# A change to a kernel

A Trainium2 kernel in Tile. Each change is traced through the code before it is run; then its result is given, and at the end why.

## The inputs

From the reference program:

~~~python
D_MODEL = 1024
BATCH = 1
SEQ = 1024
DEPTH = 1
HEAD_DIM = 64
D_MIX = D_MODEL
GDN_HEADS = (D_MIX // 2) // HEAD_DIM
GDN_WIDTH = GDN_HEADS * HEAD_DIM
SWA_Q_HEADS = (D_MIX - GDN_WIDTH) // HEAD_DIM
SWA_KV_HEADS = 2
SWA_GROUP = SWA_Q_HEADS // SWA_KV_HEADS
SWA_WIDTH = SWA_Q_HEADS * HEAD_DIM
SWA_KV_WIDTH = SWA_KV_HEADS * HEAD_DIM
WINDOW = 128
CONV_WIDTH = 4
CHUNK = 64
D_FF = ((8 * D_MODEL // 3 + 255) // 256) * 256
PROJ_WIDTH = 4 * GDN_WIDTH + 2 * GDN_HEADS + SWA_WIDTH + 2 * SWA_KV_WIDTH
EPS = 1e-6
kernel_name = 'hymba_gdn_swa_adaln'
_drawn_inputs = setup_inputs
def setup_inputs(seed: int = 0) -> dict:
    key = jax.random.key(seed)
    ks = jax.random.split(key, 20)
    f32 = jnp.float32
    nrm = lambda k, shape, scale: jax.random.normal(k, shape, f32) * scale
    gain = lambda k, shape: 1.0 + 0.1 * jax.random.normal(k, shape, f32)
    a_init = jax.random.uniform(ks[6], (DEPTH, GDN_HEADS), f32, 1.0, 16.0)
    dt = jnp.exp(jax.random.uniform(ks[7], (DEPTH, GDN_HEADS), f32, np.log(1e-3), np.log(1e-1)))
    return {
        'x': nrm(ks[0], (BATCH, SEQ, D_MODEL), 1.0),
        'c': nrm(ks[1], (BATCH, D_MODEL), 1.0),
        'w_ada': nrm(ks[2], (DEPTH, D_MODEL, 6 * D_MODEL), D_MODEL ** -0.5),
        'b_ada': nrm(ks[3], (DEPTH, 6 * D_MODEL), 0.1),
        'norm1_w': gain(ks[4], (DEPTH, D_MODEL)),
        'w_in': nrm(ks[5], (DEPTH, D_MODEL, PROJ_WIDTH), D_MODEL ** -0.5),
        'conv_w': nrm(ks[8], (DEPTH, CONV_WIDTH, 1, 3 * GDN_WIDTH), CONV_WIDTH ** -0.5),
        'a_log': jnp.log(a_init),
        'dt_bias': dt + jnp.log(-jnp.expm1(-dt)),
        'gdn_norm_w': gain(ks[9], (DEPTH, HEAD_DIM)),
        'q_norm_w': gain(ks[10], (DEPTH, HEAD_DIM)),
        'k_norm_w': gain(ks[11], (DEPTH, HEAD_DIM)),
        'sinks': nrm(ks[12], (DEPTH, SWA_Q_HEADS), 1.0),
        'w_out': nrm(ks[13], (DEPTH, D_MIX, D_MODEL), D_MIX ** -0.5),
        'norm2_w': gain(ks[14], (DEPTH, D_MODEL)),
        'w_gate': nrm(ks[15], (DEPTH, D_MODEL, D_FF), D_MODEL ** -0.5),
        'w_up': nrm(ks[16], (DEPTH, D_MODEL, D_FF), D_MODEL ** -0.5),
        'w_down': nrm(ks[17], (DEPTH, D_FF, D_MODEL), D_FF ** -0.5),
    }
def setup_inputs(seed=0):
    import zlib
    import numpy as np
    out = dict(_drawn_inputs(seed))
    spreads = {}
    factors = {'q_norm_w': 5.361, 'k_norm_w': 5.981, 'sinks': 26.984}
    for name, (base, spread) in spreads.items():
        noise = np.random.default_rng([zlib.crc32(name.encode()), seed]).standard_normal(out[name].shape)
        drawn = base * np.exp(spread * noise) if base else spread * noise
        out[name] = __import__('jax').numpy.asarray(drawn.astype(out[name].dtype))
    for name, factor in factors.items():
        out[name] = (out[name] * factor).astype(out[name].dtype)
    return out
~~~

## The kernel

This version passes the check below. Parts that the changes do not touch are left out, as marked.

~~~python
from contextlib import ExitStack
import concourse.bass as bass
import concourse.tile as tile
from concourse import mybir
from concourse.masks import make_identity
from concourse._compat import with_exitstack
F32 = mybir.dt.float32
F32R = mybir.dt.float32r
BF16 = mybir.dt.bfloat16
I32 = mybir.dt.int32
AF = mybir.ActivationFunctionType
ALU = mybir.AluOpType
AX = mybir.AxisListType
PSUM = bass.MemoryType.PSUM
P = 128
T = 1024
TH = 512
D = 1024
KT = D // P
H = 8
HD = 64
# ... lines 22 to 29 stand in the diff
NSK = 272
@with_exitstack
def tile_hybrid_layer(
    ctx: ExitStack,
# ... lines 34 to 45 left out
):
    nc = tc.nc
    pe, dve, act, pool, sp = nc.tensor, nc.vector, nc.scalar, nc.gpsimd, nc.sync
    cp = ctx.enter_context(tc.tile_pool(name="cp", bufs=1))
    wp = ctx.enter_context(tc.tile_pool(name="wp", bufs=2))
    p8 = ctx.enter_context(tc.tile_pool(name="p8", bufs=4))
    p16 = ctx.enter_context(tc.tile_pool(name="p16", bufs=4))
# ... lines 53 to 55 left out
    def t4(name, shape=(P, T), tag=None, dt=F32):
        if tag is None:
            return p4.tile(list(shape), dt, tag="s4", name=name)
        return p4.tile(list(shape), dt, tag="s4" + tag, name=name, bufs=2)
    def t2(name):
# ... lines 61 to 67 stand in the diff
            cnt["sm"] += 1
        return bank(f"q{q}", name)
    def dbank(name, tags=("u", "sw"), key="dense"):
        t = tags[cnt[key] % len(tags)]
        cnt[key] += 1
        return bank(t, name)
    def r(ap):
        return ap.bitcast(F32R)
    def bc(ap, shape):
        return ap.broadcast_to(list(shape))
    def half(hf):
        return slice(hf * TH, hf * TH + TH)
    ctx.enter_context(tc.manual_schedule(engines={mybir.EngineType.PE}))
    ident = cp.tile([P, P], F32, name="ident")
# ... lines 82 to 88 left out
    tribd = cp.tile([P, P], F32, name="tribd")
    pool.affine_select(out=tribd, in_=onesbd, compare_op=ALU.is_ge, fill=0.0, base=0,
                       pattern=[[1, P]], channel_multiplier=-1)
    cmask = cp.tile([P, HD], F32, name="cmask")
    pool.memset(cmask, 0.0)
# ... lines 94 to 105 stand in the diff
    sp.dma_start(out=sml, in_=small)
    load_x(0)
    rv = cp.tile([P, 24], F32, name="rv")
    sp.dma_start(out=rv, in_=rowvec.partition_broadcast(P))
    o = 0
    b_ada = sml[:, o:o + 48]; o += 48
    n1w = sml[:, o:o + 8]; o += 8
    n2w = sml[:, o:o + 8]; o += 8
# ... lines 114 to 118 left out
    alog_r = rv[:, 0:8]
    dtb_r = rv[:, 8:16]
    sink_r = rv[:, 16:24]
    def rsqrt(out, x, n, name):
        tmp = cp.tile([P, 3, 32], F32, tag="rsq", name=f"rsq_{name}", bufs=2)
        y, t, hx = (tmp[:, i, 0:n] for i in range(3))
        dve.tensor_scalar(out=y.bitcast(I32), in0=x.bitcast(I32), scalar1=-0.5, scalar2=1597463007.0,
                          op0=ALU.mult, op1=ALU.add)
        dve.tensor_scalar(out=hx, in0=x, scalar1=-0.5, scalar2=None, op0=ALU.mult)
# ... lines 128 to 143 stand in the diff
    def mm3(out, lhs, rhs, first, last):
        pe.matmul(out, lhsT=r(lhs[0]), rhs=r(rhs[0]), start=first, stop=False)
        pe.matmul(out, lhsT=r(lhs[0]), rhs=r(rhs[1]), start=False, stop=False)
        pe.matmul(out, lhsT=r(lhs[1]), rhs=r(rhs[0]), start=False, stop=last)
    def wpart(w, k):
        return w[0][:, k], w[1][:, k]
    def unit(ps, w, rhs, nk=KT):
# ... lines 151 to 154 left out
    def run(gen):
        for _ in gen:
            pass
    modc = cp.tile([P, 48], F32, name="modc")
    a1 = cp.tile([P, KT], F32, name="a1")
    a2 = cp.tile([P, KT], F32, name="a2")
# ... lines 161 to 163 left out
    for g in range(2):
        ps = sm(f"ps_c{g}")
        for i in range(4):
            pe.transpose(out=ps[:, i * P:(i + 1) * P], in_=bc(c_col[:, 4 * g + i:4 * g + i + 1], (P, P)), identity=ident)
        act.activation(out=cb[:, half(g)], in_=ps, func=AF.Copy)
# ... lines 169 to 175 stand in the diff
                                     accum_out=modc[:, u:u + 1])
# ... lines 177 to 194 stand in the diff
        for i in range(4):
            pe.transpose(out=pr[:, i * P:(i + 1) * P], in_=bc(rs[:, i:i + 1], (P, P)), identity=ident)
# ... lines 197 to 215 stand in the diff
            pe.matmul(ps[:, i:i + 1], lhsT=ssum[:, i * P:(i + 1) * P], rhs=ones1, start=True, stop=True)
        rs = rstd(ps, f"n1_{hf}")
        yield
        rows[hf] = rstd_row(rs, f"n1_{hf}", q)
# ... lines 220 to 236 stand in the diff
        tk = slice((i % 4) * P, (i % 4) * P + P)
        mm3(ps[:, 0:NSK], (hi[:, tk], lo[:, tk]), (wk_hi[:, k], wk_lo[:, k]), k == 0, k == KT - 1)
    def skv_out(ps, i):
        act.activation(out=abt[:, i], in_=ps[:, 256:272], func=AF.Copy)
        act.activation(out=ktok[:, i], in_=ps[:, 0:128], func=AF.Copy)
# ... lines 242 to 274 left out
    ZD = tc.dram_tile([4, P, T], F32, name="ZD")
    def gate_evac(p, hf, ps):
        z = t2(f"z{p}_{hf}")
        act.activation(out=z, in_=ps, func=AF.Silu)
        sp.dma_start(out=ZD[p, :, half(hf)], in_=z)
    qss = {}
    def wquery_evac(p, hf, ps):
        if hf == 0:
            qss[p] = t4(f"qs{p}", tag="c")
# ... lines 284 to 303 stand in the diff
    w8 = p8.tile([P, 2, KT, P], F32, tag="s8", name="w_s2")
    w4 = [t4(f"w_s3{x}", (P, KT, P)) for x in "hl"]
    ktok = t4("ktok", (P, NB, P))
    vs = t4("vs", (P, NB, P))
    ps_u = [bank(t, f"ps_{kind}{p}_0") for t, (kind, p) in zip(("u", "sw", "u", "sw"), START)]
    ps_s = [sm(f"ps_skv{i}", i) for i in range(3)]
    def start_mm(u, k):
        if u < 4:
            mm3(ps_u[u], wpart(wg[u], k), h_hl(0)(k), k == 0, k == KT - 1)
# ... lines 313 to 357 stand in the diff
            skv_mm(ps, i, k)
            if k < KT - 1:
                yield
        skv_out(ps, i)
        yield
    def chain(*gens):
        for g in gens:
            yield from g
    def tok(name):
        return cp.tile([P, H, NB], F32, name=name)
# ... lines 368 to 373 left out
    def token_gen():
        tsc = t4("tsc", (P, 16, H, NB), tag="a")
        xa, eb, ab, ue, ss_, s2, lp, gt = (tsc[:, n] for n in range(8))
        ealog = tsc[:, 8, :, 0]
        grow = tsc[:, 10:14].rearrange("p a h b -> p (a h b)").rearrange("p (a t) -> p a t", a=2)
        dve.tensor_tensor(out=xa, in0=abt[:, :, 0:8].rearrange("p b h -> p h b"),
                          in1=bc(dtb_r.unsqueeze(2), (P, H, NB)), op=ALU.add)
# ... lines 381 to 388 stand in the diff
        dve.reciprocal(out=ss_, in_=ss_)
        dve.tensor_tensor(out=ss_, in0=ss_, in1=ue, op=ALU.mult)
        dve.tensor_tensor(out=s2, in0=ss_, in1=ss_, op=ALU.mult)
        dve.tensor_scalar(out=lp, in0=s2, scalar1=1.0 / 17.0, scalar2=None, op0=ALU.mult)
# ... lines 393 to 419 left out
        sp.dma_start(out=Rd, in_=drow[64:128])
# ... lines 421 to 424 left out
    def load_row(q, p, name):
        row = t4(name, tag="e")
        for j in range(2):
            sp.dma_start(out=row[j * 64:j * 64 + 64], in_=Rv[q, 2 * p + j].partition_broadcast(64))
        return row
    AQ = tc.dram_tile([H, NB, P, 2, HD], F32, name="AQ")
    KD = tc.dram_tile([NB, P, 512], F32, name="KD")
# ... lines 432 to 439 stand in the diff
                pe.transpose(out=ps[:, i * P:(i + 1) * P], in_=src(4 * g + i), identity=ident)
            sq = t2(f"sq_{name}{g}")
# ... lines 442 to 449 stand in the diff
        for g in range(2):
            ps = sm(f"psr_{name}{g}", q[g])
            for i in range(4):
                pe.transpose(out=ps[:, i * P:(i + 1) * P], in_=wide[:, 4 * g + i].rearrange("p j d -> p (j d)"),
                             identity=ident)
# ... lines 455 to 457 left out
    def pair_stats(p):
        kn = kns[p]
        ee = ees[p] = t4(f"ee{p}", (P, 2, NB, HD), tag="a")
        for par in range(2):
            sp.dma_start(out=ee[par * 64:par * 64 + 64],
                         in_=Rv[2, 2 * p:2 * p + 2].rearrange("j (b c) -> (j b) c", c=P)[:, par * 64:par * 64 + 64]
                         .partition_broadcast(64))
        pool.tensor_tensor(out=ee, in0=ee, in1=bc(gtok[:, 2 * p:2 * p + 2].unsqueeze(3), (P, 2, NB, HD)), op=ALU.subtract)
        eef = ee.rearrange("p j b c -> p (j b) c")
# ... lines 467 to 473 stand in the diff
        rsqrt(rn.rearrange("p a b -> p (a b)"), st.rearrange("p a b -> p (a b)"), 32, f"g{p}")
        for j in range(2):
# ... lines 476 to 487 stand in the diff
        scale_rows(kn, rn[:, 0:2], f"k{p}")
        nb_row = load_row(0, p, f"nbrow{p}")
        s8 = lambda ap: ap.rearrange("p (b s c) -> p b s c", b=NB, s=2)
        dve.tensor_tensor(out=kq[p].rearrange("p b (s c) -> p b s c", s=4)[:, :, 0:4:3], in0=s8(kn), in1=s8(nb_row),
                          op=ALU.mult)
    def pair_products(p):
        kn, kb, ee = kns.pop(p), kq.pop(p), ees.pop(p)
# ... lines 495 to 514 left out
        sp.dma_start(out=KQ[:, :, p].rearrange("b s x -> s b x"), in_=kb)
# ... lines 516 to 524 left out
    def solve():
        lanes = [t4(f"lanes{g}", (P, 32, 32), tag="e") for g in range(2)]
        AQv = AQ.rearrange("h b (par g r) x c -> par g (h b) r x c", par=2, g=2)
        for g in range(2):
            for par in range(2):
                sp.dma_start(out=lanes[g][par * 64:par * 64 + 64], in_=AQv[par, g][:, :, par, g * 32:(g + 1) * 32])
# ... lines 531 to 542 stand in the diff
        dve.tensor_copy(out=xn_, in_=lanes[0].rearrange("p a b -> p b a"))
        for g in range(2):
            sp.dma_start(out=XT[:, g], in_=lanes[g])
        sp.dma_start(out=XN, in_=xn_)
    def value_gen(p):
        vt = vts.pop(p)
        bv = t4(f"bv{p}", (P, NB, 2, HD), tag="b")
        for g in range(2):
            pt = sm(f"pt_v{p}{g}")
            for i in range(4):
                b = 4 * g + i
                pe.transpose(out=pt[:, i * P:(i + 1) * P], in_=vt[:, b * P:(b + 1) * P], identity=ident)
            dve.tensor_tensor(out=bv[:, 4 * g:4 * g + 4], in0=pt.rearrange("p (b j d) -> p b j d", b=4, j=2),
                              in1=bc(beta[:, 2 * p:2 * p + 2, 4 * g:4 * g + 4].rearrange("p j b -> p b j").unsqueeze(3),
                                     (P, 4, 2, HD)), op=ALU.mult)
        sp.dma_start(out=BV[:, :, p * P:(p + 1) * P].rearrange("b s x -> s b x"), in_=bv.rearrange("p b j d -> p b (j d)"))
        yield
# ... lines 560 to 562 left out
    def key_gen():
# ... lines 564 to 572 left out
        for v in range(2):
            ks.append(p8.tile([P, 2, T], F32, tag="s8", name=f"ks{v}"))
# ... lines 575 to 579 left out
            for g in range(2):
                ps = sm(f"ps_kd{v}{g}")
                for i in range(4):
                    b = 4 * g + i
                    pe.transpose(out=ps[:, i * P:(i + 1) * P],
                                 in_=kdp[:, b].rearrange("p u d -> p (u d)"), identity=ident)
                act.activation(out=r(ks[v][:, 0, half(g)]), in_=ps, func=AF.Copy, scale=wqk)
                dve.scalar_tensor_tensor(out=r(ks[v][:, 1, half(g)]), in0=ps, scalar=wqk, in1=ks[v][:, 0, half(g)],
                                         op0=ALU.mult, op1=ALU.subtract)
# ... lines 589 to 628 stand in the diff
        st = cp.tile([P, 2, NB], F32, tag="stq", name=f"stq{p}", bufs=2)
        tok_sumsq(lambda b: q[:, b * P:(b + 1) * P], st, f"sq{p}", (2, 3))
        for j in range(2):
            dve.tensor_scalar(out=st[:, j], in0=st[:, j], scalar1=HD * EPS, scalar2=SLOPE(2 * p + j) ** 2,
                              op0=ALU.add, op1=ALU.mult)
        rn = cp.tile([P, 2, NB], F32, tag="rnq_", name=f"rnq{p}", bufs=2)
        rsqrt(rn.rearrange("p a b -> p (a b)"), st.rearrange("p a b -> p (a b)"), 16, f"s{p}")
        yield
        scale_rows(q, rn, f"s{p}", (2, 3))
        qh, ql = (t4(f"q{x}{p}", tag="d") for x in "hl")
        act.activation(out=r(qh), in_=q, func=AF.Copy)
        pool.tensor_tensor(out=r(ql), in0=q, in1=qh, op=ALU.subtract)
        pool.dma_start(out=QS[0, p], in_=r(qh))
        pool.dma_start(out=QS[1, p], in_=r(ql))
        yield
# ... lines 644 to 648 left out
    pool.affine_select(out=base, in_=base, compare_op=ALU.is_ge, fill=NEG, base=P, pattern=[[-1, 256]], channel_multiplier=1)
    pool.affine_select(out=base, in_=base, compare_op=ALU.is_gt, fill=NEG, base=0, pattern=[[1, 256]], channel_multiplier=-1)
    slopes = cp.tile([P, H], F32, name="slopes")
# ... lines 652 to 657 stand in the diff
            mixed[grp, hf] = p16.tile([P, 4, 2, TH], F32, tag="s16", name=f"mix{grp}_{hf}")
        return mixed[grp, hf]
    def put_mixed(grp, b, src, eng):
# ... lines 661 to 677 left out
        sp.dma_start(out=aqb, in_=AQ[:, b].rearrange("h p x c -> p h x c"))
# ... lines 679 to 685 left out
        ps = sm(f"psm{b}", 2)
# ... lines 687 to 697 left out
        ps = sm(f"psn{b}", 2)
# ... lines 699 to 711 left out
    def scan_chunk(c):
        b, par = c // 2, c % 2
        if par == 0:
            kvq = p8.tile([P, 4, 512], F32, tag="s8", name=f"kvq{b}")
            sp.dma_start(out=kvq[:, 0], in_=KD[b])
            sp.dma_start(out=kvq[:, 1], in_=BV[b])
            kqb = kvq[:, 2:4].rearrange("p a (i x) -> p (a i) x", i=2)
            sp.dma_start(out=kqb, in_=KQ[b])
            zon = t4(f"zon{b}", (P, 2, 4, P), tag="e")
            sp.dma_start(out=zon[:, 0], in_=ZD[:, :, b * P:(b + 1) * P].rearrange("q p t -> p q t"))
            blk[b] = kvq, kqb, zon, sm(f"po{b}", 0)
        aqb, tx = mg[b]
        kv, kqb, zon, po = blk[b]
        on = zon[:, 1].rearrange("p a t -> p (a t)")
        rs = slice(par * 64, par * 64 + 64)
        os_ = slice(64 - par * 64, 128 - par * 64)
        s0, s1 = S[c % 2], S[(c + 1) % 2]
        pk = sm(f"pk{c}", 1)
# ... lines 730 to 740 left out
        if c < 15:
# ... lines 742 to 747 left out
            for j in range(2):
# ... lines 749 to 751 left out
                dve.tensor_tensor(out=s1[js, :, js], in0=s1[js, :, js],
                                  in1=pd[js, 0:256].rearrange("p (q e) -> p q e", q=4), op=ALU.add)
        for h in range(H):
            hs = slice(h * HD, h * HD + HD)
            pe.matmul(po[os_, hs], lhsT=aqb[rs, h, 1 - par], rhs=rvt[rs, 1, hs], start=True, stop=True)
        yield
    def scan_out(b):
        zon, po = blk.pop(b)[2:4]
        z, on = zon[:, 0], zon[:, 1].rearrange("p a t -> p (a t)")
        dve.tensor_tensor(out=on, in0=on, in1=po, op=ALU.add)
        sq = t2(f"sqo{b}")
        act.activation(out=sq, in_=on, func=AF.Square)
        so = cp.tile([P, H], F32, tag="so", name=f"so{b}", bufs=2)
        dve.tensor_reduce(out=so, in_=sq.rearrange("p (h d) -> p h d", h=H), axis=AX.X, op=ALU.add)
# ... lines 766 to 785 left out
    qbt, sT, pso = {}, {}, {}
    def swa_a(b, g):
        nk = P if b == 0 else 2 * P
        k0 = 0 if b == 0 else (b - 1) * P
        if g == 0:
            qb = qbt[b] = t4(f"qb{b}", (P, H, P), dt=F32R)
            for x in range(2):
                pool.dma_start(out=qb[x * 64:x * 64 + 64],
                               in_=QS[x, :, :, b * P:(b + 1) * P].rearrange("q (j d) t -> d (q j) t", j=2))
        qb = qbt[b]
        s = sT[b, g] = t4(f"s{b}{g}", (P, 4, 256), tag="c")
        st = cp.tile([P, 6, 4], F32, tag="sst", name=f"sst{b}{g}", bufs=3)
        mx, m, e, nm, den, rec = (st[:, i] for i in range(6))
        for j in range(2):
            if j:
                yield
            ps = bank("sw", f"psS{b}{g}{j}").rearrange("p (a k) -> p a k", a=2)
            for i in range(2):
                for x in range(2):
                    pe.matmul(ps[:, i, 0:nk], lhsT=qb[:, 4 * g + 2 * i + j], rhs=r(ks[g][:, x, k0:k0 + nk]),
                              start=(x == 0), stop=(x == 1))
            for i in range(2):
                n = 2 * j + i
                dve.tensor_tensor_reduce(out=s[:, n, 0:nk], in0=ps[:, i, 0:nk], in1=base[:, 256 - nk:256],
                                         scale=1.0, scalar=NEG, op0=ALU.add, op1=ALU.max, accum_out=mx[:, n:n + 1])
        sk = sink_r[:, 4 * g:4 * g + 4].rearrange("p (i j) -> p j i", j=2)
        v2 = lambda a: a.rearrange("p (j i) -> p j i", j=2)
        dve.tensor_tensor(out=mx, in0=mx, in1=slopes[:, 4 * g:4 * g + 4], op=ALU.mult)
        dve.tensor_tensor(out=v2(m), in0=v2(mx), in1=sk, op=ALU.max)
        dve.tensor_scalar(out=nm, in0=m, scalar1=-1.0, scalar2=None, op0=ALU.mult)
        dve.tensor_tensor(out=v2(e), in0=sk, in1=v2(m), op=ALU.subtract)
        for n in range(4):
            act.activation(out=s[:, n, 0:nk], in_=s[:, n, 0:nk], func=AF.Exp, bias=nm[:, n:n + 1],
                           scale=SLOPE(4 * g + 2 * (n % 2) + n // 2), accum_out=den[:, n:n + 1])
        act.activation(out=e, in_=e, func=AF.Exp)
        dve.tensor_tensor(out=den, in0=den, in1=e, op=ALU.add)
        dve.reciprocal(out=rec, in_=den)
        pool.tensor_tensor(out=s[:, 0:2, 0:nk], in0=s[:, 0:2, 0:nk], in1=bc(rec[:, 0:2].unsqueeze(2), (P, 2, nk)), op=ALU.mult)
        for n in (2, 3):
            act.activation(out=s[:, n, 0:nk], in_=s[:, n, 0:nk], func=AF.Copy, scale=rec[:, n:n + 1])
        yield
    def swa_b(b, g):
        nx = 1 if b == 0 else 2
        blk0 = 0 if b == 0 else b - 1
        s = sT.pop((b, g))
        if g == 0:
            pso[b] = sm(f"psO{b}", 3)
        pT = t4(f"pT{b}{g}", (P, 2, 4, P), tag="d")
        for x in range(nx):
            pp = bank("sw", f"psT{b}{g}{x}").rearrange("p (n q) -> p n q", n=4)
            for n in range(4):
                pe.transpose(out=pp[:, n], in_=s[:, n, x * P:(x + 1) * P], identity=ident)
            if x == 0:
                act.activation(out=pT[:, x], in_=pp, func=AF.Copy)
            else:
                dve.tensor_copy(out=pT[:, x], in_=pp)
            yield
        for j in range(2):
            js = slice(j * 64, j * 64 + 64)
            for x in range(nx):
                pe.matmul(pso[b][js, g * 256:(g + 1) * 256], lhsT=vs[:, blk0 + x, g * HD:(g + 1) * HD],
                          rhs=pT[:, x, 2 * j:2 * j + 2], start=(x == 0), stop=(x == nx - 1))
        if g == 1:
            put_mixed(1, b, pso.pop(b).rearrange("p (a t) -> p a t", a=4), dve)
        yield
    mg = {}
    def swa_gen():
        seq = [(b, g) for b in range(NB) for g in range(2)]
        before = None
        for u in seq:
            yield from swa_a(*u)
            if before:
                yield from before
            before = swa_b(*u)
        yield from before
    x1p, ssum2 = {}, {}
    h2 = [None] * KT
    def x1(dt, hf):
        return x1p[dt // 2, hf][:, dt % 2]
    def out_proj(hf):
        for dt in range(KT):
            w = wunit(wout[dt], f"w_o{hf}{dt}")
# ... lines 868 to 877 left out
            else:
                sq = t2(f"sqx{hf}{dt}")
# ... lines 880 to 884 left out
    def norm2_gen(hf):
        ps = sm(f"ssps2{hf}")
        for i in range(4):
            pe.matmul(ps[:, i:i + 1], lhsT=ssum2[hf][:, i * P:(i + 1) * P], rhs=ones1, start=True, stop=True)
        rs = rstd(ps, f"n2{hf}")
        yield
        row = rstd_row(rs, f"n2{hf}")
        for k in range(KT):
            if h2[k] is None:
# ... lines 894 to 896 left out
                else:
                    h2[k] = [t4(f"h2{x}{k}", tag="abcd"[k - 4]) for x in "hl"]
            hi, lo = h2_hl(hf)(k)
# ... lines 900 to 935 stand in the diff
        if c % 2 == 0 and b:
            ogen = scan_out(b - 1)
            next(ogen)
# ... lines 939 to 955 stand in the diff
                next(ogen)
    run(hooks)
    ogen = scan_out(NB - 1)
    next(ogen)
# ... lines 960 to 966 stand in the diff
    for _ in range(4):
        next(out1)
    next(n2)
    for _ in range(6):
# ... lines 971 to 977 left out
    for ci, n in enumerate(FF_CHUNKS):
        for f in range(f0, f0 + n):
            w = [wunit(src[f], f"w_{x}{f}") for src, x in ((wgate, "g"), (wup, "u"))]
            if (f - f0) % 2 == 0:
                at = p16.tile([P, 2, 2, T], F32, tag="s16", name=f"act{f}")
# ... lines 983 to 1015 left out
def kernel(**inputs):
# ... lines 1017 to 1031 left out
    parts = {
# ... lines 1033 to 1038 left out
        "wmain": tiles(_np.concatenate([w_in[:, 512:1024], w_in[:, 0:512], w_in[:, 1024:2048], w_in[:, 2064:2576]], axis=1)),
# ... lines 1040 to 1047 left out
    for name, a in parts.items():
        a = _np.ascontiguousarray(a)
        arrays[f"in_{name}_dram"] = a
        args.append(nc.dram_tensor(f"in_{name}_dram", a.shape, _mybir.dt.from_np(a.dtype), kind="ExternalInput").ap())
    args.append(nc.dram_tensor("out_0_dram", (KT, P, T), _mybir.dt.float32, kind="ExternalOutput").ap())
    with _tile.TileContext(nc, schedule_with_timeline_sim=True) as tc:
        tile_hybrid_layer(tc, *args)
    res = _run(nc, [arrays], core_ids=[0])
    y = res.results[0]["out_0_dram"].reshape(D, T)
    return _np.ascontiguousarray(y.T).reshape(1, T, D)
~~~

## The check

Each version is built for the chip and then run in the instruction-level simulator with its race detector on. The run must end, and the outputs must be finite and agree with the reference within bounds. A version can fail by a data race, a semaphore race, a deadlock, NaN or inf, wrong values, a read of memory that it has not written, or a refusal by the build. The simulator fills memory that was never written with NaN and refuses most reads of bytes that still belong to an earlier tile. Tile gives a tile its slot at its first write; tiles of one tag take their slots in the order in which the code first writes them, while other ready work may be reordered; a deadlock over slots is found when the kernel is built.

## Change 1, to the kernel above

~~~diff
--- before.py
+++ after.py
@@ -22,8 +22,11 @@
 NB = T // P
 FF = 2816
 FF_CHUNKS = (6, 6, 6, 4)
-AHEAD = 4
-OUT_FROM = 12
+PRE = 0
+GATE_HOOKS = 9
+SWA_FROM = 5
+SWA_HOOKS = 36
+OUT_FROM = 29
 EPS = 1e-6
 NEG = -1.0e30
 SMALL = 123
@@ -61,7 +64,7 @@
         return cp.tile([P, TH], F32, tag="scr", name=name, bufs=3)
     def bank(tag, name):
         return psp.tile([P, TH], F32, tag=tag, name=name, bufs=P_BUFS[tag])
-    cnt = {"sm": 0, "dense": 0, "all": 0}
+    cnt = {"warm": 0, "sm": 0, "dense": 0, "all": 0}
     def sm(name, q=None):
         if q is None:
             q = cnt["sm"] % 4
@@ -94,12 +97,12 @@
     for lo in (0, 64):
         pool.affine_select(out=cmask[lo:lo + 64], in_=cmask[lo:lo + 64], compare_op=ALU.is_ge,
                            fill=NEG, base=0, pattern=[[1, HD]], channel_multiplier=-1)
-    xt = {}
+    xt, done = {}, {}
     def load_x(hf):
         for k in range(KT):
             if k % 2 == 0:
-                xt[k // 2, hf] = t4(f"xt{k}_{hf}", (P, 2, TH), tag="abcd"[2 * hf + k // 4])
-            sp.dma_start(out=xt[k // 2, hf][:, k % 2], in_=xT[k, :, half(hf)])
+                xt[k // 2, hf] = t4(f"xt{k}_{hf}", (P, 2, TH), tag="abad"[2 * hf + k // 4])
+            done["x"] = sp.dma_start(out=xt[k // 2, hf][:, k % 2], in_=xT[k, :, half(hf)])
     def xs(k, hf):
         return xt[k // 2, hf][:, k % 2]
     sml = cp.tile([P, SMALL], F32, name="sml")
@@ -128,16 +131,20 @@
         for i in range(3):
             dve.tensor_tensor(out=t, in0=y, in1=y, op=ALU.mult)
             dve.tensor_tensor(out=t, in0=t, in1=hx, op=ALU.mult)
-            dve.scalar_tensor_tensor(out=(out if i == 2 else y), in0=t, scalar=1.5, in1=y,
-                                     op0=ALU.add, op1=ALU.mult)
+            last = dve.scalar_tensor_tensor(out=(out if i == 2 else y), in0=t, scalar=1.5, in1=y,
+                                            op0=ALU.add, op1=ALU.mult)
+        return last
     def split(hi, lo, src, eng):
         act.activation(out=r(hi), in_=src, func=AF.Copy)
-        eng.tensor_tensor(out=r(lo), in0=src, in1=hi, op=ALU.subtract)
-    def wunit(src, name, kt=KT, eng=None, parts=None):
+        last = eng.tensor_tensor(out=r(lo), in0=src, in1=hi, op=ALU.subtract)
+        if eng is pool:
+            done["pool"] = last
+    def wunit(src, name, kt=KT, eng=None, parts=None, raw=None):
         if parts is None:
             w = wp.tile([P, 2, KT, P], F32, tag="w", name=name)
             parts = w[:, 0], w[:, 1]
-        raw = wp.tile([P, KT, P], F32, tag="wr", name=name + "r")
+        if raw is None:
+            raw = wp.tile([P, KT, P], F32, tag="wr", name=name + "r")
         sp.dma_start(out=raw[:, 0:kt], in_=src)
         split(parts[0][:, 0:kt], parts[1][:, 0:kt], raw[:, 0:kt], eng or pool)
         return parts
@@ -169,7 +176,7 @@
     def load_ada(u, tag=None):
         adat[u] = t4(f"ada{u}", tag=tag)
         sp.dma_start(out=adat[u], in_=ada[u])
-    def mod_col(u, eng=dve):
+    def mod_col(u, eng=dve, bias=True):
         w = adat.pop(u)
         if eng is dve:
             dve.tensor_tensor_reduce(out=w, in0=w, in1=cb, scale=1.0, scalar=0.0, op0=ALU.mult, op1=ALU.add,
@@ -177,18 +184,23 @@
         else:
             eng.tensor_tensor(out=w, in0=w, in1=cb, op=ALU.mult)
             act.activation(out=w, in_=w, func=AF.Copy, accum_out=modc[:, u:u + 1])
-        dve.tensor_tensor(out=modc[:, u:u + 1], in0=modc[:, u:u + 1], in1=b_ada[:, u:u + 1], op=ALU.add)
+        if bias:
+            dve.tensor_tensor(out=modc[:, u:u + 1], in0=modc[:, u:u + 1], in1=b_ada[:, u:u + 1], op=ALU.add)
     ada_next = [16]
     def ada_some(n, tag, eng=dve):
         for u in range(ada_next[0], ada_next[0] + n):
-            load_ada(u, tag)
+            if "kd" in done:
+                with tc.issue_after(done["kd"].ins):
+                    load_ada(u, tag)
+            else:
+                load_ada(u, tag)
             mod_col(u, eng)
         ada_next[0] += n
     def rstd(ps, name):
         ms = cp.tile([P, 4], F32, tag="ms", name=f"ms_{name}", bufs=2)
         dve.tensor_scalar(out=ms, in0=ps[:, 0:4], scalar1=1.0 / D, scalar2=EPS, op0=ALU.mult, op1=ALU.add)
         rs = cp.tile([P, 4], F32, tag="rs", name=f"rs_{name}", bufs=2)
-        rsqrt(rs, ms, 4, name)
+        rstd_done[name] = rsqrt(rs, ms, 4, name)
         return rs
     def rstd_row(rs, name, q=None):
         pr = sm(f"rowps_{name}", q)
@@ -197,19 +209,22 @@
         row = t2(f"row_{name}")
         act.activation(out=row, in_=pr, func=AF.Copy)
         return row
-    rows = {}
+    rows, rstd_done = {}, {}
     ht = [p16.tile([P, 2, 2, T], F32, tag="s16", name=f"h{k}") for k in range(4)]
     def h_hl(hf):
         return lambda k: (ht[k // 2][:, k % 2, 0, half(hf)], ht[k // 2][:, k % 2, 1, half(hf)])
-    def norm1_gen(hf, eng, q):
+    def keep_warm(n):
+        ps = sm(f"warm{cnt['warm']}", 3)
+        cnt["warm"] += 1
+        for _ in range(n):
+            pe.transpose(out=ps[:, 0:P], in_=ident, identity=ident)
+    def norm1_gen(hf, q):
         ssum = t2(f"ssum1_{hf}")
-        for k in range(KT):
-            if k == 0:
-                act.activation(out=ssum, in_=xs(k, hf), func=AF.Square)
-            else:
-                sq = t2(f"sq{k}_{hf}")
-                act.activation(out=sq, in_=xs(k, hf), func=AF.Square)
-                eng.tensor_tensor(out=ssum, in0=ssum, in1=sq, op=ALU.add)
+        act.activation(out=ssum, in_=xs(0, hf), func=AF.Square)
+        for k in range(1, KT):
+            sq = t2(f"sq{k}_{hf}")
+            act.activation(out=sq, in_=xs(k, hf), func=AF.Square)
+            dve.tensor_tensor(out=ssum, in0=ssum, in1=sq, op=ALU.add)
         yield
         ps = sm(f"ssps{hf}", q)
         for i in range(4):
@@ -220,17 +235,17 @@
         yield
     def modulate(hi, lo, out, x, row, a, sh, eng):
         if eng is dve:
-            dve.scalar_tensor_tensor(out=out, in0=x, scalar=a, in1=row, op0=ALU.mult, op1=ALU.mult)
+            done["dve"] = dve.scalar_tensor_tensor(out=out, in0=x, scalar=a, in1=row, op0=ALU.mult, op1=ALU.mult)
             act.activation(out=r(hi), in_=out, func=AF.Identity, bias=sh)
-            dve.scalar_tensor_tensor(out=r(lo), in0=out, scalar=sh, in1=hi, op0=ALU.add, op1=ALU.subtract)
+            done["lo"] = dve.scalar_tensor_tensor(out=r(lo), in0=out, scalar=sh, in1=hi, op0=ALU.add, op1=ALU.subtract)
         else:
-            eng.tensor_tensor(out=out, in0=x, in1=row, op=ALU.mult)
+            done["pool"] = eng.tensor_tensor(out=out, in0=x, in1=row, op=ALU.mult)
             act.activation(out=r(hi), in_=out, func=AF.Identity, scale=a, bias=sh)
             act.activation(out=out, in_=out, func=AF.Identity, scale=a, bias=sh)
-            dve.tensor_tensor(out=r(lo), in0=out, in1=hi, op=ALU.subtract)
+            done["lo"] = dve.tensor_tensor(out=r(lo), in0=out, in1=hi, op=ALU.subtract)
     def modulate1(k, hf, row):
         hi, lo = h_hl(hf)(k)
-        modulate(hi, lo, xs(k, hf), xs(k, hf), row, a1[:, k:k + 1], modc[:, k:k + 1], dve if hf and k % 2 == 0 else pool)
+        modulate(hi, lo, xs(k, hf), xs(k, hf), row, a1[:, k:k + 1], modc[:, k:k + 1], dve if (k % 2 == 0 if hf else k in (0, 1, 2, 7)) else pool)
     ktok, vs, abt = None, None, cp.tile([P, NB, 16], F32, name="abt")
     def skv_mm(ps, i, k):
         hi, lo = h_hl(i // 4)(k)
@@ -284,20 +299,39 @@
         act.activation(out=qss[p][:, half(hf)], in_=ps, func=AF.Copy)
     BASE = {"gk": 0, "gq": 4, "gv": 8, "gz": 12, "sq": 16}
     EVAC = {"gk": key_evac, "gq": query_evac, "gv": value_evac, "gz": gate_evac, "sq": wquery_evac}
-    def proj(kind, p, halves=(0, 1)):
-        w = wunit(wmain[BASE[kind] + p], f"w_{kind}{p}_{halves[0]}")
+    def proj(kind, p, halves=(0, 1), w=None):
+        if w is None:
+            w = wunit(wmain[BASE[kind] + p], f"w_{kind}{p}_{halves[0]}")
         for hf in halves:
             ps = dbank(f"ps_{kind}{p}_{hf}")
             yield from unit(ps, w, h_hl(hf))
             EVAC[kind](p, hf, ps)
             yield
-    ATAG = "ecdecdee"
-    START = (("gk", 0), ("gq", 0), ("gk", 1), ("gq", 1))
-    wg = [wunit(wmain[0], "w_s0", eng=dve)]
-    load_ada(0, ATAG[0])
-    load_ada(8, ATAG[0])
-    wg.append(wunit(wmain[4], "w_s1"))
-    run(norm1_gen(0, dve, 0))
+    ATAG = ("ee", "cc", "dd", "ee", "cc", "dd", "ee", "cc")
+    START = (("gk", 0), ("gk", 1), ("gq", 0), ("gq", 1))
+    def load_pair(k):
+        for u, tag in zip((k, k + 8), ATAG[k]):
+            load_ada(u, tag)
+    def mod_pair(k):
+        mod_col(8 + k, bias=False)
+        mod_col(k, bias=False)
+        dve.scalar_tensor_tensor(out=a1[:, k:k + 1], in0=modc[:, 8 + k:9 + k], scalar=n1w[:, k:k + 1],
+                                 in1=pre1[:, k:k + 1], op0=ALU.mult, op1=ALU.add)
+        dve.tensor_tensor(out=modc[:, k:k + 1], in0=modc[:, k:k + 1], in1=b_ada[:, k:k + 1], op=ALU.add)
+    pre1 = cp.tile([P, KT], F32, name="pre1")
+    dve.scalar_tensor_tensor(out=pre1, in0=b_ada[:, 8:16], scalar=1.0, in1=n1w, op0=ALU.add, op1=ALU.mult)
+    load_pair(0)
+    wg = [wunit(wmain[0], "w_s0")]
+    wg.append(wunit(wmain[1], "w_s1"))
+    load_pair(1)
+    n1 = norm1_gen(0, 0)
+    next(n1)
+    mod_pair(0)
+    keep_warm(24)
+    next(n1)
+    keep_warm(22)
+    next(n1)
+    keep_warm(24)
     wk_raw = p8.tile([P, KT, NSK], F32, tag="s8", name="wk_raw")
     wk_lo = p8.tile([P, KT, NSK], F32, tag="s8", name="wk_lo")
     wk_hi = p8.tile([P, KT, NSK], F32, tag="s8", name="wk_hi")
@@ -313,45 +347,54 @@
         else:
             for i in range(3):
                 skv_mm(ps_s[i], i, k)
-    have = [0, 1]
+    have = [0]
+    n1 = norm1_gen(1, 3)
+    w_raw = t4("w_s2r", (P, KT, P))
     for k in range(KT):
-        if k == 1:
-            wg.append(wunit(wmain[1], "w_s2", parts=(w8[:, 0], w8[:, 1])))
+        if k + 2 < KT:
+            load_pair(k + 2)
+        if k == 0:
+            sp.dma_start(out=w_raw, in_=wmain[4])
         if k == 2:
             sp.dma_start(out=wk_raw, in_=wskv)
-            split(wk_hi, wk_lo, wk_raw, pool)
-        if k == 3:
-            wg.append(wunit(wmain[5], "w_s3", parts=w4))
-        if k + 1 < KT:
-            load_ada(k + 1, ATAG[k + 1])
-            load_ada(k + 9, ATAG[k + 1])
         if k == 5:
             load_x(1)
-        if k == 6:
-            n1 = norm1_gen(1, pool, 3)
+        if k:
+            with tc.issue_after(done["dve"].ins):
+                mod_pair(k)
+        modulate1(k, 0, rows[0])
+        with tc.issue_after(done["pool"].ins):
+            if k == 0:
+                split(w8[:, 0], w8[:, 1], w_raw, pool)
+                wg.append((w8[:, 0], w8[:, 1]))
+            if k == 1:
+                wg.append(wunit(wmain[5], "w_s3", parts=w4))
+            if k in (3, 4):
+                ks_ = slice(4 * k - 12, 4 * k - 8)
+                split(wk_hi[:, ks_], wk_lo[:, ks_], wk_raw[:, ks_], pool)
+        if k == KT - 1:
             next(n1)
-        mod_col(k)
-        mod_col(8 + k)
-        dve.scalar_tensor_tensor(out=a1[:, k:k + 1], in0=modc[:, 8 + k:9 + k], scalar=1.0, in1=n1w[:, k:k + 1],
-                                 op0=ALU.add, op1=ALU.mult)
-        modulate1(k, 0, rows[0])
-        if k == 7:
             next(n1)
-        for u in range(5):
-            if u in have:
-                start_mm(u, k)
-        new = {2: 2, 4: 4, 5: 3}.get(k)
+        for u in have:
+            start_mm(u, k)
+        if k < 2:
+            keep_warm(8)
+        new = {0: 1, 2: 2, 3: 3, 4: 4}.get(k)
         if new is not None:
             have.append(new)
             for kk in range(k + 1):
                 start_mm(new, kk)
-    run(n1)
+    with tc.issue_after(done["x"].ins):
+        w_2 = [wunit(wmain[2], "w_gk2"), wunit(wmain[6], "w_gq2")]
+    next(n1)
     for u, (kind, p) in enumerate(START):
         EVAC[kind](p, 0, ps_u[u])
+        if u == 1:
+            for k in range(KT):
+                modulate1(k, 1, rows[1])
+            h_done = done["pool"], done["lo"]
     for i in range(3):
         skv_out(ps_s[i], i)
-    for k in range(KT):
-        modulate1(k, 1, rows[1])
     def skv_unit(i):
         ps = dbank(f"ps_skv{i}")
         for k in range(KT):
@@ -381,8 +424,9 @@
         act.activation(out=eb, in_=abt[:, :, 8:16].rearrange("p b h -> p h b"), func=AF.Exp, scale=-1.0)
         dve.tensor_scalar(out=ab, in0=xa, scalar1=-1.0, scalar2=None, op0=ALU.mult)
         dve.tensor_tensor(out=ab, in0=ab, in1=xa, op=ALU.min)
-        act.activation(out=ue, in_=ab, func=AF.Exp)
-        act.activation(out=ealog, in_=alog_r, func=AF.Exp)
+        last = act.activation(out=ue, in_=ab, func=AF.Exp)
+        with tc.issue_after(last.ins):
+            act.activation(out=ealog, in_=alog_r, func=AF.Exp)
         dve.tensor_scalar(out=eb, in0=eb, scalar1=1.0, scalar2=None, op0=ALU.add)
         dve.reciprocal(out=beta, in_=eb)
         dve.tensor_scalar(out=ss_, in0=ue, scalar1=2.0, scalar2=None, op0=ALU.add)
@@ -432,8 +476,7 @@
     BV = tc.dram_tile([NB, P, 512], F32, name="BV")
     KQ = tc.dram_tile([NB, P, 4, 256], F32, name="KQ")
     rnq = cp.tile([P, 4, 2, NB], F32, name="rnq")
-    def tok_sumsq(src, out, name, q=(None, None)):
-        res = []
+    def tok_sumsq(src, out, name, q=(None, None), copy=None):
         for g in range(2):
             ps = sm(f"pst_{name}{g}", q[g])
             for i in range(4):
@@ -442,8 +485,8 @@
             act.activation(out=sq, in_=ps, func=AF.Square)
             dve.tensor_reduce(out=out[:, :, 4 * g:4 * g + 4].rearrange("p j b -> p b j"),
                               in_=sq.rearrange("p (b j d) -> p b j d", b=4, j=2), axis=AX.X, op=ALU.add)
-            res.append(ps)
-        return res
+            if copy is not None:
+                act.activation(out=copy[:, half(g)], in_=ps, func=AF.Copy)
     def scale_rows(x, src, name, q=(None, None)):
         wide = t4(f"wide_{name}", (P, NB, 2, HD), tag="d")
         act.activation(out=wide, in_=bc(src.rearrange("p j b -> p b j").unsqueeze(3), (P, NB, 2, HD)), func=AF.Copy)
@@ -467,7 +510,8 @@
         dve.tensor_tensor(out=eef, in0=eef, in1=bc(cmask.unsqueeze(1), (P, 16, HD)), op=ALU.min)
         act.activation(out=ee, in_=ee, func=AF.Exp)
         st = cp.tile([P, 4, NB], F32, tag="st", name=f"st{p}", bufs=2)
-        pk = tok_sumsq(lambda b: kn[:, b * P:(b + 1) * P], st[:, 0:2], f"k{p}")
+        kd = t4(f"kd{p}", (P, NB, 2, HD), tag="b")
+        tok_sumsq(lambda b: kn[:, b * P:(b + 1) * P], st[:, 0:2], f"k{p}", copy=kd.rearrange("p b j d -> p (b j d)"))
         tok_sumsq(lambda b: kq[p][:, b, 64:192], st[:, 2:4], f"q{p}")
         dve.tensor_scalar(out=st, in0=st, scalar1=EPS, scalar2=None, op0=ALU.add)
         rn = cp.tile([P, 4, NB], F32, tag="rn", name=f"rn{p}", bufs=2)
@@ -476,12 +520,8 @@
             sp.dma_start(out=rnq[j * 64:j * 64 + 64, p], in_=rn[64 - j * 64:128 - j * 64, 2:4])
         fk = cp.tile([P, 2, NB], F32, tag="fk", name=f"fk{p}", bufs=2)
         dve.tensor_tensor(out=fk, in0=rn[:, 0:2], in1=ed[:, 2 * p:2 * p + 2], op=ALU.mult)
-        kd = t4(f"kd{p}", (P, NB, 2, HD), tag="b")
-        for g in range(2):
-            dve.tensor_tensor(out=kd[:, 4 * g:4 * g + 4], in0=pk[g].rearrange("p (b j d) -> p b j d", b=4, j=2),
-                              in1=bc(fk[:, :, 4 * g:4 * g + 4].rearrange("p j b -> p b j").unsqueeze(3), (P, 4, 2, HD)),
-                              op=ALU.mult)
-        sp.dma_start(out=KD[:, :, p * P:(p + 1) * P].rearrange("b s x -> s b x"), in_=kd.rearrange("p b j d -> p b (j d)"))
+        pool.tensor_tensor(out=kd, in0=kd, in1=bc(fk.rearrange("p j b -> p b j").unsqueeze(3), (P, NB, 2, HD)), op=ALU.mult)
+        done["kd"] = sp.dma_start(out=KD[:, :, p * P:(p + 1) * P].rearrange("b s x -> s b x"), in_=kd.rearrange("p b j d -> p b (j d)"))
         return rn
     def pair_rows(p, rn):
         kn = kns[p]
@@ -531,12 +571,12 @@
         tmp = t2("soltmp")
         for i in range(1, 31):
             n = i * (31 - i)
-            for g in range(2):
-                L = lanes[g]
-                tv = tmp[:, 0:n].rearrange("p (k r) -> p k r", k=i)
-                dve.tensor_tensor(out=tv, in0=bc(L[:, i, i + 1:32].unsqueeze(1), (P, i, 31 - i)),
+            tv = [tmp[:, g * 256:g * 256 + n].rearrange("p (k r) -> p k r", k=i) for g in range(2)]
+            for g, L in enumerate(lanes):
+                dve.tensor_tensor(out=tv[g], in0=bc(L[:, i, i + 1:32].unsqueeze(1), (P, i, 31 - i)),
                                   in1=bc(L[:, 0:i, i:i + 1], (P, i, 31 - i)), op=ALU.mult)
-                dve.tensor_tensor(out=L[:, 0:i, i + 1:32], in0=L[:, 0:i, i + 1:32], in1=tv, op=ALU.add)
+            for g, L in enumerate(lanes):
+                dve.tensor_tensor(out=L[:, 0:i, i + 1:32], in0=L[:, 0:i, i + 1:32], in1=tv[g], op=ALU.add)
         for g in range(2):
             dve.memset(lanes[g].rearrange("p a b -> p (a b)")[:, 0:1024:33], 1.0)
         xn_ = t4("xnat", (P, 32, 32), tag="a")
@@ -589,40 +629,29 @@
         yield
     PAIRS = [pair_gen(p) for p in range(4)]
     token, keys = token_gen(), key_gen()
-    dense = chain(skv_unit(3), proj("gk", 2), *(skv_unit(i) for i in range(4, NB)), proj("gk", 0, (1,)), proj("gq", 0, (1,)),
-                  proj("gk", 1, (1,)), proj("gq", 1, (1,)), proj("gq", 2), proj("gk", 3), proj("gq", 3),
-                  proj("gz", 0), proj("gz", 1), *(proj("gv", p) for p in range(4)), proj("gz", 2), proj("gz", 3))
+    dense = chain(skv_unit(3), *(proj(kind, 2, (hf,), w_2[i]) for hf in range(2) for i, kind in enumerate(("gk", "gq"))), *(skv_unit(i) for i in range(4, NB)), proj("gk", 0, (1,)), proj("gq", 0, (1,)),
+                  proj("gk", 1, (1,)), proj("gq", 1, (1,)), proj("gk", 3), proj("gq", 3),
+                  *(proj("gv", p) for p in range(4)), *(proj("sq", p) for p in range(4)), *(proj("gz", p) for p in range(4)))
     def fill(n):
         for _ in range(n):
             next(dense, None)
     def val(p):
         run(value_gen(p))
-    fill(8 + 16 + 32)
+    for i in range(12):
+        fill(6)
+        with tc.issue_after(h_done[0].ins), tc.issue_after(h_done[1].ins):
+            ada_some(1, "bcde"[2 * i % 4], pool)
+            ada_some(1, "bcde"[(2 * i + 1) % 4])
     next(token)
-    ada_some(2, "b", pool)
-    for n, visit in ((16, token), (4, token), (4, PAIRS[0]), (12, PAIRS[0]), (4, PAIRS[1]), (8, PAIRS[0]), (4, PAIRS[1]),
-                     (8, PAIRS[1]), (4, PAIRS[2]), (12, PAIRS[2]), (8, PAIRS[2]), (8, PAIRS[3]), (12, PAIRS[3]),
-                     (8, PAIRS[3])):
+    p0, p1, p2, p3 = PAIRS
+    for n, visit in ((16, token), (4, token), (4, p2), (8, p0), (12, p2), (8, p0), (6, p2), (4, p1), (4, p0), (12, p1),
+                     (8, p3), (6, p1), (10, p3), (12, p3)):
         fill(n)
-        next(visit)
-        if visit is not token:
-            ada_some(2, "b", pool)
-    solve()
-    while ada_next[0] < 48:
-        ada_some(1, "b", pool)
-    dve.scalar_tensor_tensor(out=a2, in0=modc[:, 32:40], scalar=1.0, in1=n2w, op0=ALU.add, op1=ALU.mult)
-    fill(24)
-    val(0)
-    fill(16)
-    val(1)
-    next(keys)
-    fill(16)
-    val(2)
-    next(keys)
-    fill(16)
-    val(3)
-    next(keys)
-    fill(99)
+        with tc.high_priority():
+            next(visit)
+    with tc.high_priority():
+        solve()
+    ada_some(4, "b", pool)
     QS = tc.dram_tile([2, 4, P, T], F32R, name="QS")
     def wquery_gen(p):
         q = qss.pop(p)
@@ -652,6 +681,17 @@
     for g in range(2):
         for n in range(4):
             pool.memset(slopes[:, 4 * g + n:4 * g + n + 1], SLOPE(4 * g + 2 * (n % 2) + n // 2))
+    queries = [wquery_gen(p) for p in range(4)]
+    q0, q1, q2, q3 = queries
+    values = [value_gen(p) for p in range(4)]
+    v0, v1, v2, v3 = values
+    for n, visit in ((2, v0), (2, keys), (2, v1), (6, v2), (2, keys), (6, v3), (4, keys), (6, q0), (12, q0), (4, q1), (12, q1),
+                     (4, q2), (12, q2), (4, q3), (12, q3)):
+        fill(n)
+        next(visit)
+        if visit is v0:
+            ada_some(4, "b", pool)
+    dve.scalar_tensor_tensor(out=a2, in0=modc[:, 32:40], scalar=1.0, in1=n2w, op0=ALU.add, op1=ALU.mult)
     mixed = {}
     def mixed_tile(grp, hf):
         if (grp, hf) not in mixed:
@@ -900,36 +940,19 @@
             a, sh = a2[:, k:k + 1], modc[:, 24 + k:25 + k]
             modulate(hi, lo, t2(f"xn2_{hf}{k}"), x1(k, hf), row, a, sh, (dve, pool)[k % 2])
         yield
-    sq = chain(*(proj("sq", p) for p in range(4)))
-    queries = [wquery_gen(p) for p in range(4)]
     swa, out0 = swa_gen(), out_proj(0)
-    pending = []
-    def small():
-        if pending:
-            next(pending[0], None)
-            pending.pop(0)
+    paced = {"swa": 0, "out": 0}
+    def pace(name, gen, n):
+        while paced[name] < n:
+            next(gen, None)
+            paced[name] += 1
     first = merge(0)
     for _ in range(3):
+        fill(4)
         next(first)
-    visits = {8: 0, 12: 0, 24: 1, 28: 1, 40: 2, 44: 2, 56: 3, 60: 3}
-    n_sq = n_swa = 0
-    def sq_fill(n):
-        nonlocal n_sq
-        for _ in range(n):
-            if n_sq < 64:
-                next(sq)
-                n_sq += 1
-                if n_sq >= 16 and (n_sq - 16) in SQ_VISITS:
-                    next(queries[SQ_VISITS[n_sq - 16]])
-    def swa_fill(n):
-        nonlocal n_swa
-        while n_swa < n and n_swa < 5 * 16:
-            next(swa, None)
-            n_swa += 1
-    SQ_VISITS = {4: 0, 16: 0, 20: 1, 32: 1, 36: 2, 48: 2}
+    fill(PRE)
     for c in range(2 * NB):
         b = c // 2
-        pieces = []
         if c % 2 == 0 and b + 1 < NB:
             mgen = merge(b + 1)
             next(mgen)
@@ -939,17 +962,11 @@
         hooks = scan_chunk(c)
         for hook in range(3):
             next(hooks)
-            if c < AHEAD:
-                sq_fill(-(-64 // (3 * AHEAD)))
-            else:
-                if c == AHEAD and hook == 0:
-                    next(queries[3])
-                if c == AHEAD and hook == 2:
-                    next(queries[3])
-                swa_fill(80 * (3 * (c - AHEAD) + hook - 2) // (3 * (16 - AHEAD) - 2))
-                if c >= OUT_FROM:
-                    for _ in range(2):
-                        next(out0, None)
+            at = 3 * c + hook
+            if at < GATE_HOOKS:
+                fill(-(-36 // GATE_HOOKS))
+            pace("swa", swa, 80 * (at - SWA_FROM) // SWA_HOOKS)
+            pace("out", out0, 2 * (at - OUT_FROM))
             if c % 2 == 1 and b + 1 < NB and hook < 2:
                 next(mgen)
             if c % 2 == 0 and b and hook == 2:
@@ -960,7 +977,6 @@
     for _ in range(3):
         next(out0, None)
     next(ogen)
-    swa_fill(99)
     run(swa)
     run(out0)
     out1, n2 = out_proj(1), norm2_gen(0)
~~~

### Trace

1. Hunks, in order.
- Constants: PRE 0, GATE_HOOKS 9, SWA_FROM 5, SWA_HOOKS 36, OUT_FROM 29.
- `cnt["warm"]`.
- `load_x`: tags "abad", and `done["x"]`.
- `rsqrt`, `split`, `wunit`: handles returned or kept, and an optional `raw`.
- `mod_col`, `ada_some`, `rstd`: optional bias, issue edges.
- `keep_warm` (bank q3); `norm1_gen` on DVE only.
- `modulate` keeps handles; `modulate1` makes another engine choice.
- `proj` takes `w`; ATAG changed and START reordered; `load_pair`, `mod_pair`, `pre1`.
- Start loop: new order of `wg`, untagged `w_raw`, `w_2`.
- `token_gen`: one issue edge.
- `tok_sumsq` copies to `kd` (tag b), which Pool then scales in place.
- `solve`: two temporaries.
- `dense` reordered, with "sq" inside and all "gz" last; new visit lists.
- Main loop: `fill` during merge and scan, `pace` for `swa` and `out0`.

2. Names of `done`. The first `tc.issue_after(done["pool"].ins)` is at k=0, where `modulate1(0, 0, ...)` runs on DVE. `wunit(wmain[0], "w_s0")` uses the default `pool`, so `split` has already set `done["pool"]`. `done["dve"]` is first used at k=1, after `modulate1(0)` set it. `done["lo"]` is set by every `modulate`, and `done["x"]` by `load_x(0)`. All exist before use.

3. Tags of the x tiles. Each tag has 2 slots. hf 0 takes a,a,b,b; hf 1 takes a,a,d,d. Tag d holds ada 2/10, then ada 5/13. `load_x(1)` at k=5 follows `load_pair(7)`, so its d tiles wait for `mod_pair(5)`. That pair waits for its own loads and for the DVE instruction of `modulate1(2)`, not for x of hf 1. Is there a cycle? No: the chain ends at `mod_pair(2)` and the first x loads.

4. Start groups. START is now gk0, gk1, gq0, gq1, with weights wmain[0], [1], [4], [5]. `wg[2]` is `w8`, appended at k=0, and `wg[3]` is `w4`, appended at k=1. `new` gives {0:1, 2:2, 3:3, 4:4}, so each index exists when `start_mm` uses it. `wk_hi`/`wk_lo` are split at k=3 for rows 0–3 and at k=4 for rows 4–7; group 4 joins at k=4 after that split. `w_2` takes the two "w" slots of `wg[0]` and `wg[1]`, whose last reads are at k=7, already issued. This closes.

5. `mod_pair` arithmetic: pre1 = (b+1)·n1w, and a1 = modc·n1w + pre1 = (modc+b+1)·n1w. It equals the old formula. `b_ada` is then added to `modc[:, k]` before `modulate1` reads it as the shift.

6. `kd` and `solve`. `copy=kd...` writes 512 columns for each g, covering all 1024, before Pool multiplies; Pool touches SBUF only. The `solve` temporaries have n at most 240 (15·16), so offsets 0 and 256 stay disjoint inside 512 columns. Both close.

7. Length of `dense`. `skv_unit` yields 7 + 1 = 8 times. The body of `unit` is left out, but the passing code calls `next(sq)` without a default 64 times over four `proj("sq")`, hence eight halves, so a half has at least 8 yields. Positions at 8 per half:
- skv3 ends at 8, gk2/gq2 at 40, skv4–7 at 72;
- the hf 1 halves at 104, gk3/gq3 at 136;
- gv at 200, sq at 264, gz at 328.
The gate evacuations are thus at gz0 272 and 280, gz1 288 and 296, gz2 304 and 312, gz3 320 and 328.

8. Consumption. The first loop is 12·6 = 72. The token and pair list adds 114, giving 186. The value and query list adds 90, giving 276. Do the visits come after their producers? p0 first at 104 needs gk0 and gq0 hf 1, done at 104. p3 at 158 needs 136. v3 at 206 needs 200. q0, q1, q2, q3 come at 216, 232, 248, 264, exactly where each "sq" ends. These close.

9. Tag c for `qs`: two slots, four tiles. qs2 is first written at 240, and the second visit of q0, after which qs0 has no more readers in the printed lines, is at 228. qs3 comes at 256, with q1's second visit at 244. No wait on a later PE instruction is formed.

10. Are the gates ready for the scan? Merge adds `fill(4)` three times: 288. `fill(PRE)` adds 0. At c=0, `next(hooks)` runs before `fill(-(-36 // GATE_HOOKS))`. The first part of `scan_chunk(0)` contains `sp.dma_start(out=zon[:, 0], in_=ZD[:, :, b * P:(b + 1) * P]...)`, which takes all four planes, columns 0–127. Writers done by 288: ZD[0] both halves, ZD[1] hf 0. ZD[2] hf 0 is written at 304 and ZD[3] hf 0 at 320, later in the code. The only printed writer is `sp.dma_start(out=ZD[p, :, half(hf)], in_=z)` in `gate_evac`.

11. Could the dependency tracking put those writes first? It follows accesses as the code makes them: a read coded before the write gets a write-after-read edge, so the write is held behind the read. The load therefore takes two planes of 128×128 values that nobody has written. This holds on every schedule. More yields per half would only make the gates later.

12. Later blocks. The gate hooks are at = 0..8, 4 each: 36, giving 324 in all, against 328. The last half of gz3 stops after its fourth step, so `gate_evac(3, 1, ...)` never runs and ZD[3], columns 512–1023, is never written. The old `fill(99)` that drained `dense` is gone. From b=4 the zon load meets those bytes too. At c=2 (at=6) the second block's load comes at 288+24 = 312, still before ZD[3] hf 0 at 320.

13. Where the bad bytes go. `scan_out` takes `z = zon[:, 0]`; its later lines are left out, but z is the gate of the result that ends in the mixed tiles and the output. With a NaN fill, the symptom would be NaN downstream.

14. Remaining places. `keep_warm` writes bank q3 and nobody reads it; the writes stay on TensorE, whose matmuls the Trainium skill says complete in program order. `pace` for `swa` starts at at=6 while gate groups still use the dense banks; slots come from a free pool, so no cycle appears in the printed lines. The bufs of `p4` are left out.

15. Weighing. Steps 2–9 close. Step 10 is certain and comes first: ZD planes 2 and 3 are loaded at c=0 before any write. Step 12 adds a half that is never written. The forecast is a read of never-written memory; NaN would be its consequence, the nearest alternative label.

Verdict before the run: it reads memory that it has not written, or goes out of bounds (chance of passing: 4 in 100).

### Result

The version produced NaN or inf.

~~~text
NonfiniteError: ZD_137 has 32768 nan elements, 50%
~~~

## Trying a fix

Step 10 found it: the first `zon` load takes 4·128·128 = 65536 elements of `ZD` after 288 steps, and planes 2 and 3 are the 32768 NaN, 50%. Step 12's undrained half needs curing too. Writing every hf 0 gate first, by step 296, supplies the load and leaves 32 steps for the hooks.

~~~diff
--- before.py
+++ after.py
@@ -23,5 +23,5 @@
 FF = 2816
 FF_CHUNKS = (6, 6, 6, 4)
-PRE = 0
+PRE = 8
 GATE_HOOKS = 9
 SWA_FROM = 5
@@ -632,5 +632,6 @@
     dense = chain(skv_unit(3), *(proj(kind, 2, (hf,), w_2[i]) for hf in range(2) for i, kind in enumerate(("gk", "gq"))), *(skv_unit(i) for i in range(4, NB)), proj("gk", 0, (1,)), proj("gq", 0, (1,)),
                   proj("gk", 1, (1,)), proj("gq", 1, (1,)), proj("gk", 3), proj("gq", 3),
-                  *(proj("gv", p) for p in range(4)), *(proj("sq", p) for p in range(4)), *(proj("gz", p) for p in range(4)))
+                  *(proj("gv", p) for p in range(4)), *(proj("sq", p) for p in range(4)),
+                  *(proj("gz", p, (hf,)) for hf in range(2) for p in range(4)))
     def fill(n):
         for _ in range(n):
~~~

Halves of 8 steps fit the reported 50%. The hf 0 gates end at 272, 280, 288 and 296; 276 + 12 + 8 = 296 precedes c=0. The hf 1 gates end at 328, at hook 7, before `ZD` columns from 512 are loaded at c=8 and before the mixed tiles need the slots of `ht`. Each gate weight is loaded twice in existing slots. The main risk is a second fault that the NaN hid, in `swa` or `out0` pacing. Chance of passing: 83 in 100.

The patched version passed the check.

The pass agrees with the rule and the counts: hf 0 of every gate is stored by step 296, and `dense` ends at step 328, hook 7. It tests neither hunk alone, and the patched version was not run on a chip. The patch cures the fault and the undrained half. It gives up one weight load and split per gate for both halves, and moves eight steps from the hooks to before the scan.

## Why change 1 failed

The deciding rule is that of Tile's dependency tracking: a load coded before the stores that it needs is ordered ahead of them, as the first `zon` load was ahead of the stores of gates 2 and 3. Before the change, `fill(99)` protected the load, because it drained `dense` before the scan began.

On hardware the output would likely be wrong (not run): with no NaN fill, whatever DRAM held would serve as the gate.

The trace in hindsight. The verdict's label missed: it named a read of unwritten memory, and the run was recorded as NaN or inf, which step 15 held as the nearest alternative. Step 10 decided the case, and its counts hold.

Recounted: 72, 186, 276, 288, 312, 324 and 328 all hold. Step 8 is off in "done at 104": gk0 and gq0 hf 1 end at 80 and 88, and 104 is the end of gq1 hf 1; its conclusion stands.

Step 13 is off in "the symptom would be NaN downstream": the message names `ZD` itself, the buffer that the load reads.

Step 12's second fault, 324 against 328, was not reached by the first run. The patched version lacks it, since `dense` is at 328 after hook 7.

Step 7 rested on the left-out body of `unit`, bounded by 64 calls of `next(sq)`; the 50% agrees with eight steps per half. Steps 13 and 14 also touch left-out lines. Steps 2 to 6 are not contradicted by the runs.

To carry over. When a change replaces a full drain such as `fill(99)` by counted steps of a generator, add up the steps taken before each DRAM load and compare them with the step at which every plane it reads is stored; check too that the total reaches the generator's end.
